# A change to a kernel

A Trainium2 kernel in raw Bass. Each change is traced through the code before it is run; then its result is given, and at the end why.

## The inputs

From the reference program:

~~~python
D_MODEL = 1024
BATCH = 1
SEQ = 256
DEPTH = 2
GRID_W = 64
CTX_LEN = 256
RET_HEADS = 4
RET_DK = 128
RET_DV = 256
RET_CHUNK = 128
RET_GAMMA_EXP0 = 5
NA_HEADS = 8
NA_DH = 64
NA_KH_MAX = 8
NA_KW = 16
FOU_GROUPS = 4
FOU_DG = 128
N_BRANCH = 3
D_FF = 2816
ROPE_BASE = 10000.0
LN_EPS = 1e-6
RET_QK_W = RET_HEADS * RET_DK
RET_V_W = RET_HEADS * RET_DV
NA_W = NA_HEADS * NA_DH
FOU_W = FOU_GROUPS * FOU_DG
SPLIT_SIZES = (RET_QK_W, RET_QK_W, RET_V_W, RET_V_W, NA_W, NA_W, NA_W, FOU_W, N_BRANCH * D_MODEL)
SPLIT_POINTS = tuple(sum(SPLIT_SIZES[:i + 1]) for i in range(len(SPLIT_SIZES) - 1))
D_IN = sum(SPLIT_SIZES)
DEEPNORM_ALPHA = (2 * DEPTH) ** 0.25
DEEPNORM_BETA = (8 * DEPTH) ** -0.25
kernel_name = 'hybrid_retention_natten_fnet_prefix_trunk'
~~~

The reference program's inputs, by name, type and shape:

~~~text
x: float32 [1, 256, 1024]
c: float32 [1, 1024]
ctx: float32 [1, 256, 1024]
c_ctx: float32 [1024]
ada_w: float32 [2, 1024, 9216]
ada_b: float32 [2, 9216]
ln_w: float32 [2, 3, 1024]
ln_b: float32 [2, 3, 1024]
ffa_w1: float32 [2, 1024, 2816]
ffa_w3: float32 [2, 1024, 2816]
ffa_w2: float32 [2, 2816, 1024]
mix_w_in: float32 [2, 1024, 8192]
ret_decay_logit: float32 [2, 2, 4]
ret_gn_w: float32 [2, 1024]
ret_gn_b: float32 [2, 1024]
ret_w_out: float32 [2, 1024, 1024]
na_rpb: float32 [2, 8, 15, 31]
na_w_out: float32 [2, 512, 1024]
fou_w_out: float32 [2, 512, 1024]
mix_w_o: float32 [2, 1024, 1024]
ffb_w1: float32 [2, 1024, 2816]
ffb_w3: float32 [2, 1024, 2816]
ffb_w2: float32 [2, 2816, 1024]
~~~

## The kernel

This version passes the check below. Parts that the changes do not touch are left out, as marked.

~~~python
import itertools
from contextlib import ExitStack
import concourse.bass as bass
from concourse import mybir
F32 = mybir.dt.float32
F32R = mybir.dt.float32r
ALU = mybir.AluOpType
ACT = mybir.ActivationFunctionType
AXX = mybir.AxisListType.X
P = 128
D = 1024
KD = D // P
# ... lines 13 to 15 left out
LT = SEQ // P
DEPTH = 2
FF = 2816
KF = FF // P
GRID_W = 64
ROWS = SEQ // GRID_W
RH, DK, DV = 4, 128, 256
NH, DH = 8, 64
FG = 4
RPB_R, RPB_C = 15, 31
TAB = 128
EPS = 1e-6
ALPHA = float((2 * DEPTH) ** 0.25)
C_RQ, C_RK, C_RV, C_RG = 0, 512, 1024, 2048
C_NQ, C_NK, C_NV, C_FU, C_GT = 3072, 3584, 4096, 4608, 5120
RING = 4
TAIL = RING
UN = 1024
SUBS = 3 * DEPTH
# ... lines 35 to 40 stand in the diff
    if i == SUBS - 1:
        return [(p, 0, SEQ) for p in range(KF)]
    return ([(p, 0, SEQ) for p in range(HEAD)] + [(p, 0, TOK) for p in range(HEAD, KF)] +
            [(p, SEQ, TOK) for p in range(HEAD)])
def ret_steps(l):
    first = [(r, 0, SEQ) for r in (*range(KD), *range(12, 16), *range(8, 12))]
    return first + [(r, SEQ, TOK) for r in ((*range(KD), *range(12, 16)) if l < DEPTH - 1 else ())] + [(r, SEQ, TOK) for r in range(8, 12)]
def ret_slots(l):
    out, j = [], 0
    for n, (r, lo, hi) in enumerate(ret_steps(l)):
        out.append(("unit", n, r, lo, hi))
        if KD + 2 <= n < KD + 10:
            out.append(("rope", j, ret_steps(l)[n - 2][0] - KD))
            j += 1
    return out
def plan():
    at, u = {}, 0
    def put(name, n):
        nonlocal u
# ... lines 60 to 77 left out
def trunk(nc, io, out):
    AT = plan()
    END = AT["end"]
    ctx = ExitStack()
    with ctx:
        def sem(name):
            return ctx.enter_context(nc.semaphore(name))
        def sb(name, shape, dt=F32, scope=ctx):
            return scope.enter_context(nc.sbuf_tensor(name, shape, dt))
        ps = ctx.enter_context(nc.psum_tensor("ps", [P, 8, 512], F32))
        adaT = sb("adaT", [P, DEPTH, 72])
        modT = sb("modT", [P, 2, 2, KD, 2])
        ident = sb("ident", [P, P])
        swap = sb("swap", [P, P])
        ropeC = sb("ropeC", [P, SEQ])
        ropeS = sb("ropeS", [P, SEQ])
        wmask = sb("wmask", [P, GRID_W])
        mean256 = sb("mean256", [P, P])
        gnw = sb("gnw", [P, DEPTH, KD])
# ... lines 97 to 102 stand in the diff
        vmean = sb("vmean", [P, 2, RH])
        rvs = sb("rvs", [P, 36, LT])
        rve, nhalf = rvs[:, 0:4], rvs[:, 4]
        nms = sb("nms", [P, 16])
        nmax = nms[:, 0:12].rearrange("p (a b) -> p a b", a=3)
        c2s = nms[:].rearrange("p (a b) -> p a b", a=2)
        x = sb("x_res", [P, NT, D])
        raw = sb("raw", [P, RING, UN])
        wh = sb("wh", [P, RING, UN], F32R)
        wl = sb("wl", [P, RING, UN], F32R)
        hh = sb("hh", [P, KD, TOK], F32R)
        hl = sb("hl", [P, KD, TOK], F32R)
        araw = sb("araw", [P, AR, D])
        acc = sb("acc", [P, 2, D])
        gateB = sb("gateB", [P, 2, D])
        gbias = sb("gbias", [P, D])
        crow = gbias[0:KD, 0:2 * P].rearrange("k (a p) -> k a p", a=2)
        class Scope(ExitStack):
            tag = ""
        with Scope() as s:
            lnw, lnb = sb("lnw", [P, D], scope=s), sb("lnb", [P, D], scope=s)
# ... lines 124 to 129 stand in the diff
        with Scope() as s:
            fu = sb("fu", [P, FG, TOK], scope=s)
            fA = sb("fA", [P, 2, 2, 2 * P], scope=s)
        with Scope() as s:
            nk = sb("nk", [P, 4, TOK], scope=s)
            nv = sb("nv", [P, NT, NH, P], scope=s)
        with Scope() as s:
            oh = sb("oh", [P, KD, TOK], F32R, scope=s)
            sg = sb("sg", [P, 3, TOK], scope=s)
        sb("low", [P, 6, D])
        with Scope() as ffn:
            g = sb("g", [P, KF, TOK], scope=ffn)
            sgf = sb("sgf", [P, 2, TOK], scope=ffn)
            stage_f = (sb("stage_h_f", [P, TAIL, SEQ], F32R, scope=ffn), sb("stage_l_f", [P, TAIL, SEQ], F32R, scope=ffn))
        with Scope() as mix:
            rgz = sb("rgz", [P, KD, TOK], scope=mix)
            with Scope() as s:
                kq = sb("kq", [P, 8, TOK], scope=s)
                dec = sb("dec", [P, 2, 4, SEQ], scope=s)
                dec2 = sb("dec2", [P, 2, SEQ], scope=s)
                rp = sb("rp", [P, 2, 4, SEQ], scope=s)
                rq2 = sb("rq2", [P, 2, 2, SEQ], scope=s)
                sb("before_dft", [P, 768], scope=s)
                dft_d = sb("dft_d", [P, 2 * P], scope=s)
                dft_n = sb("dft_n", [P, 2, 2, SEQ], scope=s)
            with Scope() as s:
                stage_m = (sb("stage_h_m", [P, KD, SEQ], F32R, scope=s), sb("stage_l_m", [P, KD, SEQ], F32R, scope=s))
                wo_x = sb("wo_x", [P, RING, 2, UN], F32R, scope=s)
            fh = sb("fh", [P, FG, TOK], F32R, scope=mix)
            fl = sb("fl", [P, FG, TOK], F32R, scope=mix)
            with Scope() as s:
                nq = sb("nq", [P, NH, TOK], scope=s)
            ah = sb("ah", [P, FG, TOK], F32R, scope=mix)
            al = sb("al", [P, FG, TOK], F32R, scope=mix)
            with Scope() as s:
                bias = sb("bias", [P, 4, LT, SEQ], scope=s)
                prob = sb("prob", [P, 4, TOK], scope=s)
                probT = sb("probT", [P, 2, TOK], scope=s)
            with Scope() as s:
                ol = sb("ol", [P, KD, TOK], F32R, scope=s)
        tab = nc.dram_tensor("rpb_table", [DEPTH, NH, RPB_R, TAB], F32).ap()
        loaded = [sem(f"loaded{i}") for i in range(RING)]
        w_rounded, w_split, unit_done = sem("w_rounded"), sem("w_split"), sem("unit_done")
        c_in, ident_in, const_in, pad_zero, pad_in, tab_in, dist_in, dft_in, adab_in = [
            sem(n) for n in ("c_in", "ident_in", "const_in", "pad_zero", "pad_in", "tab_in", "dist_in", "dft_in", "adab_in")]
        x_in, ctx_in, tables_set, c_turned, c_sig, c_silu = [sem(n) for n in ("x_in", "ctx_in", "tables_set", "c_turned", "c_sig", "c_silu")]
        scale_copied, shift_turned, shift_taken, shift_ctx = [sem(n) for n in ("scale_copied", "shift_turned", "shift_taken", "shift_ctx")]
# ... lines 177 to 182 stand in the diff
            sem(n) for n in ("pre_stat", "pre_rstd", "pre_norm", "h_turned", "h_mod", "h_hi", "h_lo")]
        y_half, h_mod_vec, slot_free = sem("y_half"), sem("h_mod_vec"), sem("slot_free")
        ff_sig, ff_gate, ff_mul = sem("ff_sig"), sem("ff_gate"), sem("ff_mul")
        stage_hi, stage_lo = sem("stage_hi"), sem("stage_lo")
        in_copied, rv_copied, nv_copied = sem("in_copied"), sem("rv_copied"), sem("nv_copied")
        rg_sig, rg_silu = sem("rg_sig"), sem("rg_silu")
        rope_mm, rope_done = sem("rope_mm"), sem("rope_done")
        dec_arg, dec_exp, dec_ready = sem("dec_arg"), sem("dec_exp"), sem("dec_ready")
        rv_tile, nv_tile, r_score, r_prob, r_out, r_sq, r_raw, r_var, r_vare, r_rstd, r_spread, r_taken, r_fin = [
            sem(n) for n in ("rv_tile", "nv_tile", "r_score", "r_prob", "r_out", "r_sq", "r_raw", "r_var", "r_vare", "r_rstd", "r_spread", "r_taken", "r_fin")]
        f_one, f_onec, f_two, f_hi, f_lo = [sem(n) for n in ("f_one", "f_onec", "f_two", "f_hi", "f_lo")]
        bias_in = [sem(f"bias_in{i}") for i in range(4)]
        bias_masked, nq_zero, nv_zero, nq_copied = [sem(n) for n in ("bias_masked", "nq_zero", "nv_zero", "nq_copied")]
        n_score, n_max, n_exp, n_norm, n_turn, n_turnc, n_out, n_hi, n_lo = [
            sem(n) for n in ("n_score", "n_max", "n_exp", "n_norm", "n_turn", "n_turnc", "n_out", "n_hi", "n_lo")]
        o_hi, o_lo = sem("o_hi"), sem("o_lo")
        g_sig, g_sum = sem("g_sig"), sem("g_sum")
        dve_step, pool_step = sem("dve_step"), sem("pool_step")
        stored = sem("stored")
        def tiles(i):
            return NT if i < SUBS - 2 else LT
        def htiles(i):
            return NT if i < SUBS - 1 else LT
        def post0(i):
            return sum(tiles(j) for j in range(i))
        def pre0(i):
            return sum(htiles(j) for j in range(i))
# ... lines 210 to 212 left out
        def act_modulated(i, t):
            return sum((j, k) not in VEC_TILES for j in range(i + 1) for k in range(htiles(j)) if (j, k) <= (i, t))
        def vec_modulated(i, t):
            return VEC_TILES.index((i, t)) + 1
        def eps_vec(which, i, t):
            return (i >= SUBS - 2 and t < LT) if which == 0 else (i, t) in VEC_TILES
# ... lines 219 to 252 left out
        ffns = [i for i in range(SUBS) if i % 3 != 1]
        def ff0(i):
            return sum(len(ffn_steps(j)) for j in ffns if j < i)
        def half_step(i, p, half):
            if i == SUBS - 1 or p >= HEAD:
                return p
            return p if half == 0 else KF + p
        def stage0(i):
            return sum((KF if j % 3 != 1 else KD) * (2 if both(j) else 1) for j in range(i))
# ... lines 262 to 271 left out
        N_CONST = 9
        SCORE_BANKS = (0, 1, 6)
        def q_slot(h):
            return 4 * (h % 2) + h // 2
        def streams(i):
            return 2 if tiles(i) == NT else 1
        def early(l):
            return 2 // (len(r_items[l]) // RH)
        def key_n(item):
            return TOK if item[1] == 0 else CTX
        def chunks(i):
            if i < 0:
                return [(0, 0)]
            return [(i, 2)] + ([(i + 1, 0), (i + 1, 1)] if i + 1 < SUBS else [])
        def ada0(i):
            return KD * sum(len(chunks(j)) for j in range(-1, i))
        def gate_halves(i):
            return 2 * sum(streams(j) for j in range(i))
        def chunk_streams(s, w):
# ... lines 291 to 296 stand in the diff
        MERGE_PACE = ((2, 2, 2, 0, 3, 3, 2, 0), (2, 2, 2, 2, 2, 2, 2, 0))
        MERGE_LOADS = ((0, 2, 2, 2, 2, 3, 2, 1), (0, 2, 2, 2, 2, 2, 2, 2))
        ada_ops = list(itertools.accumulate((chunk_streams(s, w) for i in range(-1, SUBS) for s, w in chunks(i) for _ in range(KD)),
                                            initial=0))
        def load_bias(queue, l, h):
            for r in range(ROWS):
                row = (l * NH + h) * RPB_R + 7 - r
                src = bass.AP(tab.tensor, offset=row * TAB, ap=[[1, GRID_W], [TAB, ROWS], [1, GRID_W]])
                part = (r % 2) * GRID_W
                queue.dma_start(bias[part:part + GRID_W, h % 4, r // 2, :].rearrange("p (r c) -> p r c", r=ROWS), src)\
                     .then_inc(bias_in[h % 4], 16)
        block = ctx.enter_context(nc.Block())
        @block.sync
        def _(sp):
            def unit(u, src):
                if u >= N_FIRST + RING:
                    sp.wait_ge(w_split, u - RING + 1)
                elif u >= RING:
                    sp.wait_ge(unit_done, u - RING + 1)
# ... lines 316 to 318 left out
            def ada_load(i, n):
                s, w = chunks(i)[n // KD]
                kt, m = n % KD, ada0(i) + n
                if m >= AR:
                    sp.wait_ge(ada_step, ada_ops[m - AR + 1])
                sp.dma_start(araw[:, m % AR, :], io["ada_w"][s // 3, kt * P:(kt + 1) * P, bass.ds((s % 3 * 3 + w) * D, D)])\
                  .then_inc(ada_loaded[m % AR], 16)
            def gate_bias(i):
                if i:
                    sp.wait_ge(gate_ready, gate_halves(i))
                c = (i % 3 * 3 + 2) * D
                sp.dma_start(gbias[:], io["ada_b"][i // 3, c:c + D].partition_broadcast(P)).then_inc(gbias_in, 16)
# ... lines 331 to 334 left out
            for u in range(N_FIRST):
                ada_load(-1, u)
                unit(u, io["ada_w"][0, u * P:(u + 1) * P, D:2 * D].rearrange("(k p) n -> p k n", p=P))
# ... lines 338 to 345 left out
            def ffn(i):
# ... lines 347 to 351 left out
                pace = FFN_ADA if i + 1 < SUBS else LAST_ADA
                for q, (p, lo, hi) in enumerate(ffn_steps(i)):
                    unit(u + 2 * q, rows(w1, p * P, P))
                    upto = min(n_ada, sum(pace[:max(q - 4, 0)]) + AR)
# ... lines 356 to 370 left out
            def mixer(l):
# ... lines 372 to 377 left out
                for k in range(KD):
                    unit(AT["rv", l] + k, rows(win, C_RV, D, k, k + 1))
# ... lines 380 to 398 left out
                for mm in range(KD):
# ... lines 400 to 403 left out
                    unit(v + 2, rows(win, c + (C_GT + D), P))
                    unit(v + 3, rows(io["na_fou_w_out"][l], c, P))
                    for n in range(MERGE_LOADS[l][mm]):
                        ada_load(i, MERGE_ADA + sum(MERGE_LOADS[l][:mm]) + n)
                    unit(v + 4, rows(win, c + (C_GT + 2 * D), P))
                for q in range(KD):
                    unit(AT["wo", l] + q, rows(io["mix_w_o"][l], 0, D, q, q + 1))
# ... lines 411 to 415 left out
            sp.wait_ge(x_ready, post0(SUBS - 1) + 1)
            sp.dma_start(out[0, 0:P, :], x[:, 0, :]).then_inc(stored, 16)
            for h in range(2):
                sp.wait_ge(x_ready, post0(SUBS - 1) + 2 + h)
# ... lines 420 to 422 left out
        def _(act):
            A = nc.scalar
            def rounded(u):
# ... lines 426 to 430 left out
                A.activation(w_home(u)[0], raw[:, s, :], ACT.Copy).then_inc(w_rounded, 1)
            def normalise(i, t):
# ... lines 433 to 435 left out
                A.activation(tB[:, t % 2], x[:, t], ACT.Identity, scale=mv[:, 1, t, 2:3],
                             bias=mv[:, 1, t, 3:4]).then_inc(pre_norm, 1)
            def modulate(i, t):
# ... lines 439 to 445 left out
                for k in range(KD):
                    ins = A.activation(tB[:, t % 2, k * P:(k + 1) * P], y[:, k], ACT.Identity, scale=modT[:, i % 2, 1, k, s:s + 1],
# ... lines 448 to 451 left out
            def high(i, t):
                if (i, t) in VEC_TILES:
                    act.wait_ge(h_mod_vec, vec_modulated(i, t))
                A.activation(hh[:, :, t * P:(t + 1) * P], tB[:, t % 2].rearrange("p (k n) -> p k n", k=KD),
                             ACT.Copy).then_inc(h_hi, 1)
            def stage(i, u, src, n, q):
# ... lines 458 to 467 left out
                A.activation(sh_[:, q % slots(i)], src[:, k0, half * SEQ:(half + 1) * SEQ], ACT.Copy).then_inc(stage_hi, 1)
# ... lines 469 to 482 left out
            def begin(i, u):
# ... lines 484 to 487 left out
                if i == 0:
                    normalise(i, 0)
                    act.wait_ge(unit_done, N_FIRST)
                    A.copy(gateB[0:2, 0], ps[0:2, 0:2].rearrange("p a n -> p (a n)")).then_inc(scale_copied, 1)
# ... lines 492 to 507 left out
                    high(i, 1)
                    for j in range(n, RING):
                        rounded(u + j)
                    return
                modulate(i, 0)
                modulate(i, 1)
            def ffn(i):
                u, m = AT["w13", i], ff0(i)
                B, steps = in_banks(i), ffn_steps(i)
                for q, (p, lo, hi) in enumerate(steps):
                    v, j = u + 2 * q, q % 2
                    if htiles(i) == NT and q in (3, 5):
                        normalise(i, 2 + q // 4)
                    if q >= len(steps) - TAIL:
                        stage(i, AT["w2", i], g, KF, q - (len(steps) - TAIL))
                    rounded(v + 4)
                    act.wait_ge(unit_done, v + 1)
                    act.wait_ge(ff_mul, m + q + 1)
                    A.activation(sgf[:, j, lo:hi], ps[:, B[2 * j], lo:hi], ACT.Sigmoid).then_inc(ff_sig, 1)
                    if htiles(i) == NT and q in (3, 5):
# ... lines 528 to 533 stand in the diff
                if HEAD <= q < HEAD + 4:
                    dst, name = ((swap, "k_swap"), (ropeC, "k_rope_c"), (ropeS, "k_rope_s"), (wmask, "k_wmask"))[q - HEAD]
                    act.dma_start(dst[:], io[name]).then_inc(const_in, 16)
                elif HEAD + 4 <= q < HEAD + 4 + DEPTH:
                    l = q - HEAD - 4
                    act.dma_start(gnw[:, l, :], io["ret_gn_w"][l].rearrange("(k p) -> p k", p=P), allow_slow_non_contiguous=True).then_inc(const_in, 16)
                    act.dma_start(gnb[:, l, :], io["ret_gn_b"][l].rearrange("(k p) -> p k", p=P), allow_slow_non_contiguous=True).then_inc(const_in, 16)
                elif q == HEAD + 4 + DEPTH:
                    act.dma_start(lgt[:], io["ret_decay_logit"].rearrange("l d h -> (l d h)").partition_broadcast(P)).then_inc(const_in, 16)
                    act.wait_ge(pad_in, 16 * DEPTH)
                    for l in range(DEPTH):
                        act.dma_start(tab[l].rearrange("h r c -> (h r) c"), pad[:, l, :]).then_inc(tab_in, 16)
                elif q == HEAD + 7 + DEPTH:
                    act.wait_ge(tab_in, 16 * DEPTH)
                    act.wait_ge(const_in, 16 * N_CONST)
                    A.activation(small[:, 0], lgt[:], ACT.Abs).then_inc(lg_abs, 1)
                    act.wait_ge(lg_abs, 1)
                    A.activation(small[:, 1], small[:, 0], ACT.Exp, scale=-1.0).then_inc(lg_exp, 1)
            def decay(l, h):
# ... lines 553 to 556 left out
                A.activation(dec[:, h % 2, 0:2], dec[:, h % 2, 0:2], ACT.Exp)
                A.activation(dec2[:], dist[:, 2], ACT.Exp, scale=small[:, 5, f:f + 1])
                A.activation(dec[:, h % 2, 2:4], dist[:, 3], ACT.Exp, scale=small[:, 5, b:b + 1]).then_inc(dec_exp, 1)
            def retention(l):
# ... lines 561 to 564 left out
                for t, (h, s) in enumerate(items):
# ... lines 566 to 571 left out
                    A.activation(rq2[:, t % 2], y, ACT.Square).then_inc(r_sq, 1)
                    A.copy(kq[:, h::4, s * SEQ:(s + 1) * SEQ], y).then_inc(r_raw, 1)
            def attention(l, N):
                items, b = n_items[l], n0[l]
                per = len(items) // NH
                for t in range(len(items) + 5):
                    if 3 <= t < len(items) + 3:
# ... lines 579 to 584 left out
                        A.copy(o[:, :, ::-1] if items[v][1] == 0 else o, y).then_inc(n_turnc, 1)
                    if t < len(items):
# ... lines 587 to 590 left out
                        A.activation(prob[:, t % 4, 0:n], ps[:, SCORE_BANKS[t % 3], 0:n], ACT.Exp, bias=nmax[:, t % 3, 1:2],
# ... lines 592 to 594 left out
                    if t == len(items):
                        act.wait_ge(n_score, b + len(items))
                        A.copy(oh[:, 0:4, 0:N], rgz[:, 0:4, 0:N]).then_inc(o_hi, 1)
                    if t == len(items) + 4:
                        act.wait_ge(n_out, b + len(items))
                        for p in (4, 6):
                            A.copy(oh[:, p:p + 2, 0:N], rgz[:, p:p + 2, 0:N]).then_inc(o_hi, 1)
                    if t >= 5 and (t - 4) % (2 * per) == 0:
                        pr = (t - 4) // (2 * per) - 1
                        act.wait_ge(n_out, b + 2 * per * (pr + 1))
                        A.copy(ah[:, pr, 0:N], ps[:, 4 + pr % 2, 0:N]).then_inc(n_hi, 1)
            def mixer(l):
# ... lines 607 to 622 left out
                for p in range(4):
# ... lines 624 to 626 left out
                    A.activation(rp[:, p % 2].rearrange("p a n -> p (a n)").rearrange("p (a n) -> p a n", a=2)[:, :, 0:N],
# ... lines 628 to 637 left out
                for t, (gr, s) in enumerate(f_items[l]):
                    act.wait_ge(f_two, f0[l] + t + 1)
                    A.copy(fh[:, gr, s * SEQ:(s + 1) * SEQ], ps[:, 6 + t % 2, 0:SEQ]).then_inc(f_hi, 1)
# ... lines 641 to 644 left out
                for j in range(8):
                    rounded(u + 4 + j)
                    if j >= 4:
                        act.wait_ge(unit_done, u + j + 1)
                        for a in range(2):
                            p0 = DH * a
                            o, y = (w[p0:p0 + DH].rearrange("p (r c) -> p r c", c=GRID_W) for w in (nq[:, 4 * a + j - 4, 0:N], ps[:, j - 4, 0:N]))
                            ins = A.activation(o[:, 0:ROWS, ::-1], y[:, 0:ROWS], ACT.Copy, scale=DH ** -0.5)
                            if N > SEQ:
                                ins = A.activation(o[:, ROWS:], y[:, ROWS:], ACT.Copy, scale=DH ** -0.5)
                        ins.then_inc(nq_copied, 1)
                u = AT["nv", l]
                for t in range(NT):
                    act.wait_ge(*((nv_tile, (NT - 1) * l + t + 1) if t < NT - 1 else (unit_done, u + 4)))
                    for a in range(2):
                        ins = A.copy(nv[:, t, a::2, DH * a:DH * a + DH],
# ... lines 661 to 664 left out
                def gate(v, mm, w):
                    act.wait_ge(unit_done, v + 2 * w + 1)
                    act.wait_ge(g_sum, 40 * l + 5 * mm + 2 * w + 1)
                    A.activation(sg[:, w, 0:N], ps[:, (0 if mm else 7, 2, 5)[w], 0:N], ACT.Sigmoid).then_inc(g_sig, 1)
# ... lines 669 to 689 left out
            A.activation(c2s, ps[:, 5, 0:2 * KD].rearrange("p (a k) -> p a k", a=2), ACT.Sigmoid).then_inc(c_sig, 1)
# ... lines 691 to 696 left out
            for l in range(DEPTH):
# ... lines 698 to 702 left out
                if 3 * l + 3 < SUBS:
                    begin(3 * l + 3, AT["w13", 3 * l + 3])
        @block.gpsimd
        def _(pool):
# ... lines 707 to 734 left out
            G.memset(mean256[:], 1.0 / DV)
            G.memset(nhalf, -0.5).then_inc(tables_set, 1)
            norm(0, False, True)
            for l in range(DEPTH):
# ... lines 739 to 757 left out
                norm(3 * l + 3, True, 3 * l + 3 < SUBS)
        @block.vector
        def _(dve):
# ... lines 761 to 766 left out
            def f(ap):
                return ap.bitcast(F32)
            def split(u):
# ... lines 770 to 774 left out
                V.tensor_tensor(low, raw[:, s, :], f(high), ALU.subtract).then_inc(w_split, 1)
            def ada(i, n):
                s, w = chunks(i)[n // KD]
                kt, m = n % KD, ada0(i) + n
                dve.wait_ge(ada_loaded[m % AR], 16 * (m // AR + 1))
                for st in range(chunk_streams(s, w)):
                    c = c2[:, st, kt:kt + 1]
                    if kt == 0:
                        if m:
                            dve.wait_ge(ada_mm, ada_sums(i) + (0, gate_halves(i + 1) - gate_halves(i), gate_halves(i + 1) - gate_halves(i) + mod_sums(i))[n // KD])
                        ins = V.tensor_scalar(acc[:, st], araw[:, m % AR], c, None, ALU.mult)
                    else:
                        dve.wait_ge(ada_step, ada_ops[m - 1] + st + 1)
                        ins = V.scalar_tensor_tensor(out=acc[:, st], in0=araw[:, m % AR], scalar=c, in1=acc[:, st], op0=ALU.mult, op1=ALU.add)
                    ins.then_inc(ada_step, 1)
            def take_gates(i, st, banks):
                dve.wait_ge(gbias_in, 16 * (i + 1))
                for h in range(2):
                    dve.wait_ge(ada_mm, ada_sums(i) + 2 * st + h + 1)
                    w = slice(h * 512, (h + 1) * 512)
                    V.scalar_tensor_tensor(out=gateB[:, st, w], in0=ps[:, banks[h], :], scalar=float(DV), in1=gbias[:, w], op0=ALU.mult,
# ... lines 796 to 803 left out
            def turned_mods(i, w):
# ... lines 805 to 807 left out
                dve.wait_ge(ada_mm, ada_sums(i + 1) - 1 + w)
                for st in range(ns):
                    b0 = free_bank(i, st)
                    y = ps[:, b0:b0 + 2].rearrange("p a n -> p (a n)").rearrange("p (k n) -> p k n", k=KD)
# ... lines 812 to 816 left out
            def mixer_mods(i, w, st):
# ... lines 818 to 820 left out
                b0 = mod_bank(w, st)
                dve.wait_ge(ada_mm, ada_sums(i) + gate_halves(i + 1) - gate_halves(i) + w * ns + st + 1)
                y = ps[:, b0:b0 + 2].rearrange("p a n -> p (a n)").rearrange("p (k n) -> p k n", k=KD)
# ... lines 824 to 840 left out
            def residual_half(i, t, h):
                k, a, b = i - 1, tA[:, t % 2], OUT_BANKS[i - 1][t]
                u, n = (AT["wo", k // 3], KD) if k % 3 == 1 else (AT["w2", k], KF)
                w = slice(h * 512, (h + 1) * 512)
                if h == 0:
                    dve.wait_ge(y_half, k - SUBS + 3)
# ... lines 847 to 855 left out
            def normalise(i, t):
                dve.wait_ge(pre_rstd, pre0(i) + t + 1)
                dve.wait_ge(pre_norm, pre0(i) + t)
                V.tensor_scalar(tB[:, t % 2], x[:, t], mv[:, 1, t, 0:1], mv[:, 1, t, 2:3], ALU.subtract, ALU.mult).then_inc(pre_norm, 1)
# ... lines 860 to 888 left out
            def front(i, t):
                a = tA[:, t % 2]
                dve.wait_ge(post_stat, post0(i - 1) + t + 1)
                link(V.scalar_tensor_tensor(out=a, in0=a, scalar=mv[:, 0, t, 0:1], in1=lnw[:], op0=ALU.subtract, op1=ALU.mult))
                dve.wait_ge(post_rstd, post0(i - 1) + t + 1)
                n = 2 if i == SUBS and t == 1 else 1
                for h in range(n):
                    w = slice(h * D // n, (h + 1) * D // n)
                    V.scalar_tensor_tensor(out=x[:, t, w], in0=a[:, w], scalar=mv[:, 0, t, 2:3], in1=lnb[:, w], op0=ALU.mult,
                                           op1=ALU.add).then_inc(x_ready, 1)
                if i < SUBS and t < htiles(i):
                    dve.wait_ge(x_ready, post0(i - 1) + t + 1)
                    stats(x[:, t], 1, i, t, pre_stat)
            def rest(i, t):
                dve.wait_ge(h_hi, pre0(i) + t + 1)
                V.tensor_tensor(hl[:, :, t * P:(t + 1) * P], tB[:, t % 2].rearrange("p (k n) -> p k n", k=KD),
                                f(hh[:, :, t * P:(t + 1) * P]), ALU.subtract).then_inc(h_lo, 1)
# ... lines 906 to 940 left out
            def begin(i, u):
# ... lines 942 to 946 left out
                if not both(i - 1):
                    residual(i, 0)
                    residual_half(i, 1, 0)
                    if i < SUBS:
                        front(i, 0)
                    residual_half(i, 1, 1)
                    if i == SUBS:
                        front(i, 0)
                    front(i, 1)
                if i < SUBS and both(i - 1):
# ... lines 957 to 964 left out
                elif i < SUBS:
# ... lines 966 to 973 left out
            def stage(i, src, n, q):
# ... lines 975 to 977 left out
                V.tensor_tensor(sl_[:, q % slots(i)], src[:, k0, half * SEQ:(half + 1) * SEQ], f(sh_[:, q % slots(i)]),
                                ALU.subtract).then_inc(stage_lo, 1)
# ... lines 980 to 993 left out
                    return
                for q in range(TAIL, n * (2 if both(i) else 1)):
                    split(u + q)
                    stage(i, src, n, q)
                    if both(i):
                        k0 = q - n
                        if k0 == 4:
                            residual(i + 1, 0)
                        if k0 == 6:
                            residual(i + 1, 1)
                        if k0 == 8:
                            front(i + 1, 0)
                        if k0 == 10:
                            front(i + 1, 1)
                        if k0 == 16:
                            rest(i + 1, 0)
                        if k0 == 18:
                            rest(i + 1, 1)
            def ffn(i):
# ... lines 1013 to 1019 stand in the diff
                    if i == 0 and q == HEAD + 8 + DEPTH:
                        decay_logs()
                    if htiles(i) == NT:
                        if i == 0 and q in (1, 2):
                            dve.wait_ge(ctx_in, 16 * LT)
                            stats(x[:, 1 + q], 1, 0, 1 + q, pre_stat)
                        if i and q == 0:
                            residual(i, 3)
                        if i and q in (1, 3):
                            front(i, 2 + q // 2)
                        if q == 4:
# ... lines 1031 to 1036 stand in the diff
                    if htiles(i) == NT and q == 6:
                        rest(i, 3)
                    split(v + 5)
                    dve.wait_ge(ff_gate, m + q + 1)
                    dve.wait_ge(unit_done, v + 2)
                    V.tensor_tensor(g[:, p, lo:hi], sgb, ps[:, B[2 * j + 1], lo:hi], ALU.mult).then_inc(ff_mul, 1)
                    if q == gate_step:
                        for st in range(streams(i)):
                            b0 = free_bank(i, st)
                            take_gates(i, st, (b0, b0 + 1))
                    if i + 1 < SUBS and q in (17, 22):
                        turned_mods(i, (q - 17) // 5)
                    for _ in range(pace[q]):
                        ada(i, n)
                        n += 1
                assert n == n_ada
                down(i, AT["w2", i], g, KF)
            def decay_logs():
                dve.wait_ge(lg_exp, 1)
                link(V.tensor_scalar(small[:, 2], small[:, 1], 2.0, None, ALU.add))
# ... lines 1057 to 1099 left out
            def retention(l):
# ... lines 1101 to 1105 left out
                def finish(t):
                    h, s = items[t]
                    w = slice(s * SEQ, (s + 1) * SEQ)
# ... lines 1109 to 1132 left out
            def attention(l, N):
# ... lines 1134 to 1150 left out
                def low(p, n):
                    dve.wait_ge(o_hi, 3 * l + max(p // 2, 1))
                    V.tensor_tensor(ol[:, p:p + n, 0:N], rgz[:, p:p + n, 0:N], f(oh[:, p:p + n, 0:N]), ALU.subtract).then_inc(o_lo, 1)
                for t in range(len(items) + 5):
# ... lines 1155 to 1164 left out
                    if t >= 5 and (t - 4) % (2 * per) == 0:
                        pr = (t - 4) // (2 * per) - 1
                        dve.wait_ge(n_hi, 4 * l + pr + 1)
                        V.tensor_tensor(al[:, pr, 0:N], ps[:, 4 + pr % 2, 0:N], f(ah[:, pr, 0:N]), ALU.subtract).then_inc(n_lo, 1)
# ... lines 1169 to 1173 left out
            def mixer(l):
# ... lines 1175 to 1206 left out
                for t in range(NT):
# ... lines 1208 to 1217 left out
                    V.tensor_tensor(rv[:, t].rearrange("p (h n) -> p h n", h=RH), y,
                                    m.unsqueeze(2).broadcast_to([P, RH, DV]), ALU.subtract).then_inc(rv_copied, 1)
# ... lines 1220 to 1223 left out
                for t in range(len(f_items[l]) + 1):
# ... lines 1225 to 1229 left out
                    if t >= 1:
                        gr, s = f_items[l][t - 1]
                        dve.wait_ge(f_hi, f0[l] + t)
                        V.tensor_tensor(fl[:, gr, s * SEQ:(s + 1) * SEQ], ps[:, 6 + (t - 1) % 2, 0:SEQ],
                                        f(fh[:, gr, s * SEQ:(s + 1) * SEQ]), ALU.subtract).then_inc(f_lo, 1)
# ... lines 1235 to 1248 left out
                for st in range(streams(i)):
# ... lines 1250 to 1254 left out
                for mm in range(KD):
# ... lines 1256 to 1280 left out
                    for n in range(MERGE_PACE[l][mm]):
                        ada(i, MERGE_ADA + sum(MERGE_PACE[l][:mm]) + n)
# ... lines 1283 to 1291 left out
            for l in range(DEPTH):
# ... lines 1293 to 1297 left out
                begin(3 * l + 3, AT["w13", 3 * l + 3] if 3 * l + 3 < SUBS else END)
        @block.tensor
        def _(pe):
            T = nc.tensor
            def three(out, a, b, start, stop):
                T.matmul(out, a[0], b[0], start=start, stop=False)
                T.matmul(out, a[0], b[1], start=False, stop=False)
                return T.matmul(out, a[1], b[0], start=False, stop=stop)
# ... lines 1306 to 1314 left out
                    c = (row + kt) * P
                    ins = three(ps[:, bank, n0:n], (wh[:, s, c:c + P], wl[:, s, c:c + P]),
                                (src[0][:, kt, n0:n], src[1][:, kt, n0:n]), kt == 0, kt == kts - 1)
                if last:
                    ins.then_inc(unit_done, 1)
            def first(u):
                s = u % RING
                pe.wait_ge(loaded[s], 16 * (u // RING + 1))
                for h in range(2):
                    ins = T.matmul(ps[0:2, h, :], c2[:, :, u], raw[:, s, h * 512:(h + 1) * 512], start=u == 0, stop=u == KD - 1)
                ins.then_inc(unit_done, 1)
            def shift_turn(st):
                pe.wait_ge(ada_step, ada_ops[KD - 1] + st + 1)
                if st:
                    pe.wait_ge(shift_taken, st)
                for k in range(KD):
                    ins = T.transpose(ps[:, 6 + k // 4, (k % 4) * P:(k % 4 + 1) * P], acc[:, st, k * P:(k + 1) * P], ident[:])
                ins.then_inc(shift_turned, 1)
            def ada_gates(i, st, banks):
# ... lines 1334 to 1339 stand in the diff
                    for st in range(htiles(i + 1) // LT):
                        c = 2 * (w * KD + k) + st
                        ins = T.matmul(ps[:, bank, c:c + 1], acc[:, st, k * P:(k + 1) * P], mean256[:, 0:1], start=True, stop=True)
                ins.then_inc(ada_mm, 1)
            def ada_turns(i, w):
                pe.wait_ge(ada_step, ada_ops[ada0(i) + (w + 2) * KD])
                for st in range(htiles(i + 1) // LT):
                    for k in range(KD):
                        ins = T.transpose(ps[:, free_bank(i, st) + k // 4, (k % 4) * P:(k % 4 + 1) * P], acc[:, st, k * P:(k + 1) * P], ident[:])
                ins.then_inc(ada_mm, 1)
            def mixer_turn(i, w, st):
                pe.wait_ge(ada_step, ada_ops[ada0(i) + (w + 2) * KD])
                before = 4 * (i // 3) + w * (htiles(i + 1) // LT) + st
                if before:
                    pe.wait_ge(mod_taken, before)
                b0 = mod_bank(w, st)
                for k in range(KD):
                    ins = T.transpose(ps[:, b0 + k // 4, (k % 4) * P:(k % 4 + 1) * P], acc[:, st, k * P:(k + 1) * P], ident[:])
                ins.then_inc(ada_mm, 1)
            def turn(i, t):
                b = h_bank(i, t)
                pe.wait_ge(pre_norm, pre0(i) + t + 1)
                for k in range(KD):
                    ins = T.transpose(ps[:, b + k // 4, (k % 4) * P:(k % 4 + 1) * P], tB[:, t % 2, k * P:(k + 1) * P], ident[:])
                ins.then_inc(h_turned, 1)
            def project(l):
                i, u, (sh_, sl_) = 3 * l + 1, AT["wo", l], stage_m
                pe.wait_ge(g_sum, 5 + 40 * l + 5 * (KD - 1) + 1)
                for t in range(tiles(i)):
# ... lines 1369 to 1376 left out
                    for q, h in [(q, h) for q in range(KD) for h in range(2)] if first else [(q, h) for h in range(2) for q in range(KD)]:
# ... lines 1378 to 1387 left out
                        w = slice(h * 512, (h + 1) * 512)
# ... lines 1389 to 1399 left out
            def down(i, u, n):
                sh_, sl_ = stage_f
                def product(q, t, first=False, last=False, hs=(0, 1)):
                    s, c = (u + q) % RING, t % LT * P
                    a = (sh_[:, q % TAIL, c:c + P], sl_[:, q % TAIL, c:c + P])
                    for h in hs:
                        w = slice(h * 512, (h + 1) * 512)
# ... lines 1407 to 1425 left out
                t0 = LT if both(i) else 0
                for t in range(t0, t0 + LT):
                    if t > t0 and not both(i):
                        for h in range(2):
                            for q in range(total - TAIL, total):
                                ins = product(q, t, last=q == total - 1, hs=(h,))
                                if h:
                                    ins.then_inc(unit_done, 1)
                                elif q == total - 1:
                                    ins.then_inc(y_half, 1)
                        continue
                    for q in range(total - TAIL, total):
                        if t == t0:
                            staged(q)
                        ins = product(q, t, last=q == total - 1)
                        if t > t0:
                            ins.then_inc(unit_done, 1)
                        elif q == total - 1:
                            ins.then_inc(y_tile, 1)
# ... lines 1445 to 1451 stand in the diff
                pe.wait_ge(h_lo, pre0(i) + LT)
                for q, (p, lo, hi) in enumerate(ffn_steps(i)):
                    v, j = u + 2 * q, q % 2
                    if hi == TOK and lo == 0:
                        pe.wait_ge(h_lo, pre0(i + 1))
                    pe.wait_ge(ff_mul, m + q + 1)
                    form_a(v, B[2 * j], src, hi, n0=lo)
                    if htiles(i) == NT and q in (3, 5):
                        turn(i, 2 + q // 4)
# ... lines 1461 to 1467 stand in the diff
                    if i + 1 < SUBS and q == 22:
                        pe.wait_ge(mods_ready, 2 * i + 3)
                        ada_turns(i, 1)
                    form_a(v + 1, B[2 * j + 1], src, hi, n0=lo)
                pe.wait_ge(gate_ready, gate_halves(i + 1))
                if i + 1 < SUBS:
                    pe.wait_ge(mods_ready, 2 * (i + 2))
                down(i, AT["w2", i], KF)
            def token_form(u, n, width_, tile_done, order, banks_free, between={}):
                kt_per = UN // width_
                def product(k, t):
                    s = (u + k) % RING
                    for kk in range(kt_per):
                        kt = k * kt_per + kk
                        a = (hh[:, kt, t * P:(t + 1) * P], hl[:, kt, t * P:(t + 1) * P])
                        for h in range(width_ // 512):
                            w = slice(kk * 512 + h * 512, kk * 512 + (h + 1) * 512)
                            ins = three(ps[:, t * (width_ // 512) + h, :], a, (wh[:, s, w], wl[:, s, w]),
                                        kt == 0, kt == KD - 1)
# ... lines 1487 to 1507 left out
            def ret_scores(l, t):
# ... lines 1509 to 1512 left out
                for j, kt in enumerate(range(NT) if s == 0 else range(LT, NT)):
                    ins = T.matmul(ps[:, 2 * (t % 2) + j // 2, (j % 2) * SEQ:(j % 2 + 1) * SEQ],
# ... lines 1515 to 1517 left out
            def retention(l):
                items, b = r_items[l], r0[l]
                def values(t):
# ... lines 1521 to 1525 left out
                    for a in range(2):
                        for j, kt in enumerate(kts):
# ... lines 1528 to 1530 left out
                            ins = T.matmul(ps[:, 4 + t % 2, a * SEQ:(a + 1) * SEQ], rv[:, kt, c:c + P], rp[:, t % 2, j],
                                           start=j == 0, stop=j == len(kts) - 1)
                    ins.then_inc(r_out, 1)
                def variance(t):
# ... lines 1535 to 1537 left out
                    for q in range(LT):
                        for a in range(2):
                            ins = T.matmul(ps[:, 6, q:q + 1], rq2[:, t % 2, a, q * P:(q + 1) * P], mean256[:, 0:1],
                                           start=a == 0, stop=a == 1)
                    ins.then_inc(r_var, 1)
                def spread(t):
# ... lines 1544 to 1546 left out
                    for q in range(LT):
                        ins = T.matmul(ps[:, 7, q * P:(q + 1) * P], rve[:, t % 4, q:q + 1].broadcast_to([P, P]), ident[:],
# ... lines 1549 to 1570 left out
            def attention(l):
                items, b = n_items[l], n0[l]
                per = len(items) // NH
                def scores(t):
# ... lines 1575 to 1578 left out
                    T.matmul(ps[:, SCORE_BANKS[t % 3], 0:key_n(items[t])], nq[:, q_slot(h), c:c + P],
                             nk[:, h // 2, s * SEQ:TOK], start=True, stop=True).then_inc(n_score, 1)
                def turned(t):
# ... lines 1582 to 1584 left out
                    for j in range(key_n(items[t]) // P):
                        w = slice(j * P, (j + 1) * P)
                        ins = T.transpose(ps[:, 2 + t % 2, w], prob[:, t % 4, w], ident[:])
                    ins.then_inc(n_turn, 1)
                def values(t):
# ... lines 1590 to 1596 left out
                    for j, kt in enumerate(kts):
                        ins = T.matmul(ps[:, 4 + pr % 2, c:c + P], nv[:, kt, h], probT[:, t % 2, j * P:(j + 1) * P],
# ... lines 1599 to 1611 left out
            def mixer(l):
# ... lines 1613 to 1621 left out
                for m, slot in enumerate(slots):
# ... lines 1623 to 1628 left out
                    if slot[0] == "rope":
                        _, j, k = slot
                        pe.wait_ge(in_copied, c0 + 3 + KD + j + 1)
                        T.matmul(ps[:, B[m % 4], 0:SEQ], swap[:], kq[:, k, 0:SEQ], start=True, stop=True).then_inc(rope_mm, 1)
# ... lines 1633 to 1650 left out
                token_form(AT["rv", l], KD, D, rv_tile, (1, 2, 0, 3), rv_banks, {NT - 2: first_scores})
# ... lines 1652 to 1656 left out
                for t in range(len(f_items[l]) + 1):
                    if t < len(f_items[l]):
# ... lines 1659 to 1664 left out
                        for a in range(2):
                            c = s * SEQ + a * P
                            ins = T.matmul(ps[:, 4 + t % 2, a * SEQ:(a + 1) * SEQ], fu[:, gr, c:c + P], dft_d[:], start=True, stop=True)
# ... lines 1668 to 1671 left out
                    if t >= 1:
# ... lines 1673 to 1676 left out
                        for a in range(2):
                            for part in range(2):
                                ins = T.matmul(ps[:, 6 + v % 2, 0:SEQ], fA[:, v % 2, a, part * P:(part + 1) * P],
# ... lines 1680 to 1686 left out
                token_form(AT["nv", l], 4, 512, nv_tile, range(NT), nv_banks,
                           {1 + st: lambda st=st: ada_gates(i, st, (6 - 2 * st, 7 - 2 * st)) for st in range(streams(i))})
# ... lines 1689 to 1715 left out
            for a in range(2):
                T.transpose(ps[:, 5, a * KD:(a + 1) * KD], crow[:, a], ident[0:KD, 0:KD]).then_inc(c_turned, 1)
            pe.wait_ge(c_silu, 1)
            for u in range(N_FIRST):
                first(u)
                if u == RING - 1:
                    pe.wait_ge(adab_in, 16 * DEPTH)
                    for l in range(DEPTH):
                        T.transpose(ps[:, 6, l * 72:(l + 1) * 72], adarow[:, l, :], ident[0:72, 0:72]).then_inc(adab_turned, 1)
# ... lines 1725 to 1729 left out
            for k in range(KD):
                c = 2 * (KD + k)
                ins = T.transpose(ps[:, 0, c:c + 2], gateB[0:2, 0, k * P:(k + 1) * P], ident[0:2, 0:2])
            ins.then_inc(first_mm, 1)
            shift_turn(1)
            pe.sem_inc(ada_mm, 1)
# ... lines 1736 to 1740 left out
def constants():
# ... lines 1742 to 1745 left out
    C, S = np.zeros((P, SEQ), f32), np.zeros((P, SEQ), f32)
# ... lines 1747 to 1749 left out
    for half, p in enumerate((pos // GRID_W, pos % GRID_W)):
        ang = p.astype(f32)[None, :] * freq[:, None]
        for a in range(2):
            rows = slice(half * 2 * q + a * q, half * 2 * q + (a + 1) * q)
# ... lines 1754 to 1780 left out
def kernel(**inputs):
# ... lines 1782 to 1791 left out
    out = nc.dram_tensor("out_0", (1, SEQ, D), F32, kind="ExternalOutput").ap()
# ... lines 1793 to 1795 left out
~~~

## The check

Each version is built for the chip and then run in the instruction-level simulator with its race detector on. The run must end, and the outputs must be finite and agree with the reference within bounds. A version can fail by a data race, a semaphore race, a deadlock, NaN or inf, wrong values, a read of memory that it has not written, or a refusal by the build. The simulator fills memory that was never written with NaN and refuses most reads of bytes that still belong to an earlier tile.

## Change 1, to the kernel above

~~~diff
--- before.py
+++ after.py
@@ -35,6 +35,7 @@
 AR = 2
 HEAD = 7
 FFN_ADA = (0,) * HEAD + (2, 2, 2, 2, 0) * 3 + (0,) * HEAD
+GATE_STEP = (9, 12)
 LAST_ADA = (1,) * KD + (0,) * (KF - KD)
 N_FIRST = KD
 def ffn_steps(i):
@@ -97,6 +98,7 @@
         gnb = sb("gnb", [P, DEPTH, KD])
         lgt = sb("lgt", [P, DEPTH * 2 * RH])
         small = sb("small", [P, 6, DEPTH * 2 * RH])
+        meanr = sb("meanr", [P, P], F32R)
         c2 = sb("c2", [P, 2, KD])
         st = sb("st", [P, 2, 2, 12])
         mv = sb("mv", [P, 2, NT, 4])
@@ -124,6 +126,9 @@
             tA, tB = sb("tA", [P, 2, D], scope=s), sb("tB", [P, 2, D], scope=s)
             adarow = tA[0:72, 1, 0:2 * P].rearrange("p (l c) -> p l c", l=DEPTH)
             pad = tA[0:NH * RPB_R, 0, 0:DEPTH * TAB].rearrange("p (l c) -> p l c", l=DEPTH)
+        with Scope() as s:
+            sb("before_accs", [P, 2, D], scope=s)
+            accs = sb("accs", [P, 2, 2, D], F32R, scope=s)
         with Scope() as s:
             rv = sb("rv", [P, NT, RH * DV], scope=s)
             dist = sb("dist", [P, 4, 2, SEQ], scope=s)
@@ -177,6 +182,7 @@
         lg_abs, lg_exp, lg_ready = sem("lg_abs"), sem("lg_exp"), sem("lg_ready")
         ada_loaded = [sem(f"ada_loaded{i}") for i in range(AR)]
         ada_step, adab_turned, adab_copied, adab_ready = [sem(n) for n in ("ada_step", "adab_turned", "adab_copied", "adab_ready")]
+        acc_hi, acc_lo, mean_ready = sem("acc_hi"), sem("acc_lo"), sem("mean_ready")
         gbias_in, first_mm, ada_mm, mod_taken, gate_ready, mods_ready = [sem(n) for n in ("gbias_in", "first_mm", "ada_mm", "mod_taken", "gate_ready", "mods_ready")]
         y_tile, ln_in, post_stat, post_rstd, x_ready = [sem(n) for n in ("y_tile", "ln_in", "post_stat", "post_rstd", "x_ready")]
         pre_stat, pre_rstd, pre_norm, h_turned, h_mod, h_hi, h_lo = [
@@ -291,6 +297,8 @@
             return streams(s) if w == 2 else htiles(s) // LT
         def mod_sums(i):
             return htiles(i + 1) // LT if i % 3 == 1 else 1
+        def acc_splits(i):
+            return sum(streams(j) for j in ffns if j < i)
         def ada_sums(i):
             return 1 + gate_halves(i) + 2 * sum(mod_sums(j) for j in range(i))
         MERGE_ADA = KD + 2
@@ -528,6 +536,12 @@
                         modulate(i, 2 + q // 4)
                     if i == 0:
                         tables(q)
+                    if q == GATE_STEP[i + 1 < SUBS] - 1:
+                        if i == 0:
+                            A.activation(meanr[:], mean256[:], ACT.Copy).then_inc(mean_ready, 1)
+                        for st in range(streams(i)):
+                            act.wait_ge(ada_step, ada_ops[ada0(i) + KD] - streams(i) + st + 1)
+                            A.activation(accs[:, 0, st], acc[:, st], ACT.Copy).then_inc(acc_hi, 1)
                     rounded(v + 5)
                 down(i, AT["w2", i], g, KF)
             def tables(q):
@@ -1013,7 +1027,7 @@
                 u, m = AT["w13", i], ff0(i)
                 B, steps = in_banks(i), ffn_steps(i)
                 n_ada, n = KD * len(chunks(i)), 0
-                pace, gate_step = (FFN_ADA, 12) if i + 1 < SUBS else (LAST_ADA, 9)
+                pace, gate_step = FFN_ADA if i + 1 < SUBS else LAST_ADA, GATE_STEP[i + 1 < SUBS]
                 for q, (p, lo, hi) in enumerate(steps):
                     v, j = u + 2 * q, q % 2
                     sgb = sgf[:, j, lo:hi]
@@ -1031,6 +1045,10 @@
                             rest(i, 2)
                     if q >= len(steps) - TAIL:
                         stage(i, g, KF, q - (len(steps) - TAIL))
+                    if q == gate_step:
+                        for st in range(streams(i)):
+                            dve.wait_ge(acc_hi, acc_splits(i) + st + 1)
+                            V.tensor_tensor(accs[:, 1, st], acc[:, st], f(accs[:, 0, st]), ALU.subtract).then_inc(acc_lo, 1)
                     split(v + 4)
                     dve.wait_ge(ff_sig, m + q + 1)
                     V.tensor_tensor(sgb, sgb, ps[:, B[2 * j], lo:hi], ALU.mult).then_inc(ff_gate, 1)
@@ -1334,6 +1352,13 @@
                 pe.wait_ge(ada_step, ada_ops[ada0(i) + KD])
                 for h in range(2):
                     T.matmul(ps[:, banks[h], :], mean256[:], acc[:, st, h * 512:(h + 1) * 512], start=True, stop=True).then_inc(ada_mm, 1)
+            def split_gates(i, st, banks):
+                pe.wait_ge(mean_ready, 1)
+                pe.wait_ge(acc_lo, acc_splits(i) + st + 1)
+                for h in range(2):
+                    w = slice(h * 512, (h + 1) * 512)
+                    T.matmul(ps[:, banks[h], :], meanr[:], accs[:, 0, st, w], start=True, stop=False)
+                    T.matmul(ps[:, banks[h], :], meanr[:], accs[:, 1, st, w], start=False, stop=True).then_inc(ada_mm, 1)
             def ada_mods(i, w, bank):
                 pe.wait_ge(ada_step, ada_ops[ada0(i) + (w + (2 if i >= 0 else 1)) * KD])
                 for k in range(KD):
@@ -1445,7 +1470,7 @@
             def ffn(i):
                 u, m = AT["w13", i], ff0(i)
                 B, src = in_banks(i), (hh, hl)
-                gate_step = 12 if i + 1 < SUBS else 9
+                gate_step = GATE_STEP[i + 1 < SUBS]
                 if i % 3 == 2 and not both(i - 1):
                     turn(i, 0)
                     turn(i, 1)
@@ -1461,7 +1486,7 @@
                     if q == gate_step:
                         for st in range(streams(i)):
                             b0 = free_bank(i, st)
-                            ada_gates(i, st, (b0, b0 + 1))
+                            split_gates(i, st, (b0, b0 + 1))
                     if i + 1 < SUBS and q == 17:
                         pe.wait_ge(gate_ready, gate_halves(i + 1))
                         ada_turns(i, 0)
~~~

### Trace

1. The diff, hunk by hunk.
 - `GATE_STEP = (9, 12)` replaces two literals.
 - `meanr` is [P, P] F32R in `ctx`, 512 bytes per partition.
 - A new scope holds `before_accs` [P, 2, D] and `accs` [P, 2, 2, D] F32R.
 - Semaphores `acc_hi`, `acc_lo`, `mean_ready` are new. `acc_splits(i)` counts streams over earlier FFNs.
 - ACT, at `q == GATE_STEP[...] - 1`, rounds `mean256` into `meanr` (i = 0) and `acc[:, st]` into `accs[:, 0, st]`.
 - DVE, at `q == gate_step`, writes the remainder into `accs[:, 1, st]`.
 - PE `split_gates` replaces `ada_gates` in `ffn`: two F32R matmuls per half into `banks[h]`.

2. Step constants. `i + 1 < SUBS` is True for i < 5, so `GATE_STEP[True]` = 12, and `GATE_STEP[False]` = 9 for i = 5. These equal the removed literals. The ACT step is 11, or 8 for i = 5.

3. Does the ACT step find `acc` finished, without a cycle? `FFN_ADA` is seven zeros, then `2, 2, 2, 2, 0`. DVE therefore runs ops n = 0..7 of chunk 0 at q = 7..10. ACT at q = 11 waits for `ada_ops[ada0(i) + KD] - streams(i) + st + 1`. With two streams that is the last-but-one and the last increment of kt = 7. DVE gives both by the end of its q = 10, and DVE waits for `acc_hi` only at q = 12. For i = 5, `LAST_ADA` gives one op at q = 0..7, ACT runs at q = 8 and DVE at q = 9. At the end of ACT's q = 11, nothing in DVE's q = 11 needs more than `ff_sig`, which ACT gave earlier in that step. No cycle closes here.

4. Counts. `ffns` = 0, 2, 3, 5. `tiles` is NT for i < 4, so streams are 2, 2, 2, 1. `acc_splits` gives 0, 2, 4, 6, and `acc_hi` reaches 1, 2 in the first FFN and 7 in the last. `acc_lo` follows the same values. Each semaphore has one incrementing engine, so the thresholds stand for the right writes.

5. Operands. `meanr` and `accs` are both F32R and both are written as F32R, by ACT Copy or by the DVE subtract, whose inputs are `acc` and `f(accs[:, 0, st])`, a F32 view. Each half is 512 columns, one bank, with `start=True` then `start=False` on the same region. The Trainium skill's PSUM page makes the first matmul clear the bank's bits and the second accumulate, so the pair sums properly. `ada_mm` is incremented once per half, as before. The value 1/256 is a power of two, so rounding `meanr` loses nothing.

6. Where does `accs` lie? The earlier scope holds `lnw`, `lnb` [P, D] (4096 bytes each), then `tA` and `tB` [P, 2, D] (8192 bytes each). From the scope base: `lnw` 0..4095, `lnb` 4096..8191, `tA` 8192..16383, `tB` 16384..24575. That scope closes, so the next starts at the same base. This agrees with `rv` + `dist` = 16384 + 8192 = 24576, and with `sb("low", [P, 6, D])` = 24576, which reserves the region for good. `before_accs` takes 0..8191 and `accs` 8192..24575. So `accs[:, 0, st]` is exactly `tA[:, st]`, and `accs[:, 1, st]` is exactly `tB[:, st]`.

7. Is `tB` idle at q = 12? In a full FFN the last writers are `normalise` and `modulate` at q = 3 and 5. The last reader on DVE is `rest(i, 3)` at q = 6, which first waits for `h_hi`, so ACT's `high` read is over. PE's transposes of `tB` precede `modulate` by `h_turned`. DVE's own write at q = 12 comes after these. `tB` is free.

8. Is `tA` idle at q = 11 for i = 2 or 3? `residual(i, 3)` runs at q = 0, and `front(i, 2)`, `front(i, 3)` at q = 1 and 3. `front` ends in `x_ready`, and later steps feed ACT through normalisation. `tA` is next written by `residual(i + 1, 0)` in `down`, after `take_gates` has waited for `ada_mm` from the PE reads. Those cases are free.

9. Is `tA` idle at q = 11 for i = 0? The same scope defines `pad = tA[0:NH * RPB_R, 0, 0:DEPTH * TAB]`: partitions 0..119, 256 floats, in `tA[:, 0]`. Its last use is in `tables(q)`: at `q == HEAD + 4 + DEPTH` = 7 + 4 + 2 = 13, ACT does `act.wait_ge(pad_in, 16 * DEPTH)` and then `act.dma_start(tab[l]..., pad[:, l, :])`. The new `A.activation(accs[:, 0, st], acc[:, st], ACT.Copy)` with st = 0 runs at q = 11, two steps earlier, over all 1024 columns of `tA[:, 0]` on 128 partitions. The pad bytes are overwritten before they are sent to `tab`.

10. What orders the accesses? The DMAs that fill `pad` signal `pad_in`. The one printed wait on it is ACT's at q = 13. At q = 11 ACT has waited for `unit_done`, `ff_mul` and `ada_step`, none of which carries those DMAs' completion. The DMA page says the full increment is what shows that the data landed, so the fill and the activation are two unordered writes of the same bytes. The issuing lines of the fill are left out; an unseen earlier wait could order that one pair.

11. The second pair: the activation writes at q = 11, and the q = 13 DMA, issued from the ACT queue, reads those bytes. ACT never waits for `acc_hi`. The signals it takes from DVE by q = 13 need a count: `ff_mul` is waited at m + q + 1 before step q's own increment, by PE before the product too, so it runs ahead by an initial allowance. At two buffers, 14 means steps 0..11 are done, and DVE takes `acc_hi` at step 12. That wait therefore does not carry the write's completion, if DVE learns of it only at step 12. Issue order alone is no proof of completion for a DMA.

12. If both pairs happened to be ordered, `tab` would hold the conditioning sums of `acc` in place of the relative position table, `load_bias` would read them in both mixers, and the attention outputs would be finite but wrong. The values are thus spoiled on any schedule, with the conflict appearing earlier.

13. `adarow` in `tA[:, 1]` is read by PE inside the first loop, long before q = 11, and `adab_turned` precedes the modulation that ACT consumes. No trouble there. `mean256` is set by Pool before its first `norm`, and the first normalised tiles that ACT uses come after that.

14. Weighing. The fault is the overlay of `accs[:, 0, 0]` on the live `pad` in the first FFN. The race detector meets unordered accesses at the ACT write against the `pad` fill, and then at the DMA read. Wrong values would only show at the final comparison, so they rank second. The forecast is failure by a data race.

Verdict before the run: it fails with a data race (chance of passing: 4 in 100).

### Result

The version failed with a data race.

~~~text
RaceCondition: Single-core race (core 0)
WRITE(accs) without proper synchronization with prior op WRITE(tA) that updates pad_in to 16, but this WRITE only waited on pad_in >= 0. The prior op is SDMA packets on HWDGE queue of Activation (qActDynamicHW) engines 0,1,2,3,4,5,6,7,8,9,10,11,12,13,14 (#5 on engine 0).
Prior Instruction I-1563 : ACT DMACopy wait:S[pad_zero]>=1 out=[dt.float32@tA_set+48:[[2048, 120], [1, 31]]] in=[dt.float32@in_na_rpb_set:[[31, 120], [1, 31]]] queue=qActDynamicHW mode=Copy oob_is_err=True cce_op=AluOpType.bypass single_packet=False ant_dge_precooked=True  update:S[pad_in]+=16
Current Instruction I-1739 : ACT Activation wait:S[ada_step]>=31 out=[dt.float32r@accs_set:[[4096, 128], [1, 1024]]] in=[dt.float32@acc_set:[[2048, 128], [1, 1024]], 0, 1, 0] func=ActivationFunctionType.Copy  update:S[acc_hi]++1
~~~

## Trying a fix

Steps 9 and 10 found it: `WRITE(accs)` I-1739 overwrites `tA` bytes filled by I-1563, whose `pad_in` it never awaited. Step 11's read of `pad` needs ordering too. Sending `pad` earlier and awaiting `tab_in` covers both; the scratch stays where it is.

~~~diff
--- before.py
+++ after.py
@@ -540,4 +540,5 @@
                         if i == 0:
                             A.activation(meanr[:], mean256[:], ACT.Copy).then_inc(mean_ready, 1)
+                            act.wait_ge(tab_in, 16 * DEPTH)
                         for st in range(streams(i)):
                             act.wait_ge(ada_step, ada_ops[ada0(i) + KD] - streams(i) + st + 1)
@@ -546,4 +547,8 @@
                 down(i, AT["w2", i], g, KF)
             def tables(q):
+                if q == HEAD:
+                    act.wait_ge(pad_in, 16 * DEPTH)
+                    for l in range(DEPTH):
+                        act.dma_start(tab[l].rearrange("h r c -> (h r) c"), pad[:, l, :]).then_inc(tab_in, 16)
                 if HEAD <= q < HEAD + 4:
                     dst, name = ((swap, "k_swap"), (ropeC, "k_rope_c"), (ropeS, "k_rope_s"), (wmask, "k_wmask"))[q - HEAD]
@@ -555,7 +560,4 @@
                 elif q == HEAD + 4 + DEPTH:
                     act.dma_start(lgt[:], io["ret_decay_logit"].rearrange("l d h -> (l d h)").partition_broadcast(P)).then_inc(const_in, 16)
-                    act.wait_ge(pad_in, 16 * DEPTH)
-                    for l in range(DEPTH):
-                        act.dma_start(tab[l].rearrange("h r c -> (h r) c"), pad[:, l, :]).then_inc(tab_in, 16)
                 elif q == HEAD + 7 + DEPTH:
                     act.wait_ge(tab_in, 16 * DEPTH)
~~~

At q = 7 ACT waits for both fills and issues both table stores; at q = 11 it waits for `tab_in` 32 before writing `accs`. Fill, read and overwrite are then chained, with unchanged totals on both semaphores. No space is added, and the fill is issued before the FFN, so no cycle is expected. The remaining risk is a later conflict on `tA` or `tB` that this race hid, likely small because later writers follow the PE reads. Chance of passing: 85 in 100.

The patched version passed the check.

The run confirms that `pad` is sent out before `accs` overwrites it; no chip ran the patched version. It cures the fault and keeps the split. ACT gives up freedom, waiting for the fills at q = 7 and the stores at q = 11. "Step 11's read of `pad` needs ordering too" is inexact: it was ordered, but after the overwrite. That the fill is issued before the FFN rests on left-out lines.

## Why change 1 failed

The deciding rule is the Trainium skill's, on its DMA page: only the full completion increment shows that a DMA's bytes have landed. Before change 1, no printed line wrote the bytes of `pad` between the fill and q = 13. By the code a chip would be harmed too (not run): `tab` would get conditioning sums; the filled columns would get them only where the fill had landed before the overwrite.

The trace in hindsight. The forecast was right. Step 9 decided it, resting on the byte map of step 6; step 10 named the pair in the message.

Step 11 is false where the second pair is called open. "That wait therefore does not carry the write's completion" is wrong for `ff_mul` too: in DVE's q = 11, `split(v + 5)` waits for ACT's `rounded(v + 5)`, which stands after the new activations, before DVE gives `ff_mul`; and ACT at q = 13 also waits for `unit_done` at `v + 1`. PE gives that after `split_gates` at q = 12, which waited on `acc_lo`, which DVE gave after `acc_hi`. The activation's write is therefore complete before the DMA to `tab`: ordered, but the wrong way round. Step 14 repeats the error in "and then at the DMA read".

So step 12's wrong table follows from the code (not run) where the fill lands before the overwrite. Step 12's "on any schedule" is too strong: the message shows the fill and the overwrite unordered, and a fill that lands later puts its columns of the table back. Step 10's doubt about left-out lines is settled: no earlier wait ordered the pair.

Step 3 is false in "nothing in DVE's q = 11 needs more than `ff_sig`": `split(v + 5)` reads what ACT's `rounded(v + 5)` writes, and that call stands after the new activations. Its conclusion stands, since at q = 11 those activations wait only for `ada_step` counts that DVE gives by q = 10.

To carry over. When a new buffer is laid over a scope by padding, list every tensor and view beneath it, and check that each use of the old bytes, by a DMA or by an engine, is ordered to be complete before the new first write. For a DMA, fill or store, a wait for its full completion count gives that order; issue order ahead of an engine's write does not.
